# A change to a kernel

A Trainium2 kernel in Tile. Each change is traced through the code before it is run; then its result is given, and at the end why.

## The inputs

From the reference program:

~~~python
D_MODEL = 1024
BATCH = 1
SEQ = 256
DEPTH = 2
CHUNK = 64
EPS = 1e-6
ROPE_BASE = 10000.0
RET_HEADS = 4
RET_DIM = 128
RET_VDIM = 128
ATT_HEADS = 8
ATT_DIM = 64
ATT_LEFT_CHUNKS = 8
REL_CLIP = 128
REL_SIZE = CHUNK - 1 + REL_CLIP + 1
SB_HEADS = 16
SB_DIM = 64
SB_BLOCK = 128
N_EXPERTS = 16
N_GROUPS = 4
TOP_K = 2
D_EXPERT = 512
N_EVEN = (DEPTH + 1) // 2
N_ODD = DEPTH // 2
RET_W = RET_HEADS * RET_DIM
RET_VW = RET_HEADS * RET_VDIM
ATT_W = ATT_HEADS * ATT_DIM
EVEN_IN = 2 * RET_W + 2 * RET_VW + 3 * ATT_W
EVEN_MIX = RET_VW + ATT_W
EVEN_SPLITS = (RET_W, 2 * RET_W, 2 * RET_W + RET_VW, 2 * RET_W + 2 * RET_VW,
               2 * RET_W + 2 * RET_VW + ATT_W, 2 * RET_W + 2 * RET_VW + 2 * ATT_W)
SB_W = SB_HEADS * SB_DIM
ODD_IN = 3 * SB_W
HEAD_DIM = 64
ROPE_DIM = HEAD_DIM // 4
ROPE_THETA = 500000.0
Q_BLOCK = 128
FOX_HEADS = D_MODEL // (2 * HEAD_DIM)
NSA_HEADS = D_MODEL // (2 * HEAD_DIM)
NSA_KV_GROUPS = 2
NSA_HPG = NSA_HEADS // NSA_KV_GROUPS
def setup_inputs(seed=0):
    out = dict(first_inputs(seed))
    for name, value in second_inputs(seed + 1).items():
        if name != "x":
            out[name + "_2"] = value
    return out
def setup_inputs(seed=0):
    import zlib
    import numpy as np
    out = dict(_drawn_inputs(seed))
    spreads = {}
    factors = {'att_q_norm_g': 8.0,
     'att_k_norm_g': 3.837,
     'ev_cmp_pos_k_2': 29.431,
     'ev_cmp_pos_v_2': 4.089,
     'od_lambda_2': 8.0,
     'od_subln_g_2': 64.0,
     'att_rel_bias': 3.241}
    for name, (base, spread) in spreads.items():
        noise = np.random.default_rng([zlib.crc32(name.encode()), seed]).standard_normal(out[name].shape)
        drawn = base * np.exp(spread * noise) if base else spread * noise
        out[name] = __import__('jax').numpy.asarray(drawn.astype(out[name].dtype))
    for name, factor in factors.items():
        out[name] = (out[name] * factor).astype(out[name].dtype)
    return out
~~~

## The kernel

This version passes the check below. Parts that the changes do not touch are left out, as marked.

~~~python
import math
from collections import deque
from contextlib import ExitStack, contextmanager
import numpy as np
import concourse.bass as bass
import concourse.tile as tile
from concourse import mybir
from concourse._compat import with_exitstack
F32 = mybir.dt.float32
F32R = mybir.dt.float32r
BF16 = mybir.dt.bfloat16
I32 = mybir.dt.int32
# ... lines 13 to 17 left out
P = 128
D = 1024
S = 256
# ... lines 21 to 37 left out
_INS = [
    "x", "c", "ada_w", "ada_b", "norm1_g", "norm2_g", "even_w_in", "even_w_out", "att_q_norm_g",
    "att_k_norm_g", "att_rel_bias", "odd_w_in", "odd_w_out", "router_w", "router_b", "exp_w_gate",
    "exp_w_up", "exp_w_down", "mem_2", "positions_2", "sandwich_g_2", "mem_norm_g_2", "ev_w_in_2",
# ... lines 42 to 46 left out
def _pack(parts):
    offs, cols, n = {}, [], 0
    for name, a in parts:
# ... lines 50 to 53 left out
        cols.append(full)
        n += a.shape[1]
    return np.ascontiguousarray(np.concatenate(cols, axis=1)), offs
def shape_constants():
# ... lines 58 to 67 left out
        ("before", np.tile(np.concatenate([np.arange(4)[None, :] > np.arange(4)[:, None],
                                           np.arange(4)[None, :] < np.arange(4)[:, None]], axis=1).reshape(1, 32), (P, 1))),
# ... lines 70 to 72 left out
        ("slots", np.tile(np.arange(1, 257), (P, 1))),
# ... lines 74 to 87 left out
    t = np.arange(S)
# ... lines 89 to 107 left out
class Net:
    def __init__(self, ctx, tc, I, C, ko, fo):
        self.tc, self.nc, self.I, self.C = tc, tc.nc, I, C
# ... lines 111 to 113 left out
        self.gp = en(tc.tile_pool(name="gp", bufs=1))
        self.ring = en(tc.tile_pool(name="ring", bufs=RING))
        self.hl = en(tc.tile_pool(name="hl", bufs=HL))
        self.sp = en(tc.tile_pool(name="sp", bufs=2))
# ... lines 118 to 124 left out
        self.stream, self.split_units, self.raws, self.live, self.hold = deque(), deque(), {}, 0, False
# ... lines 126 to 132 left out
    def phase(self, name, ring=0, shared=False):
# ... lines 134 to 177 left out
    def load(self, src):
        if len(src.shape) == 4:
            raw = self.slot([P, src.shape[2], src.shape[3]])
# ... lines 181 to 183 left out
        return self.fetch(self.slot([P, src.shape[0] // P, src.shape[1]]), src)
    def slot(self, shape):
        pool = self.turn[self.nload % len(self.turn)]
        self.nload += 1
        return pool.tile(shape, F32, tag="hTlo" if pool is self.htp else "w", name="w")
# ... lines 189 to 202 left out
    def plan_rows(self, W, ks=None):
        nk, n = W.shape[0] // P, W.shape[1]
        kr, ku = self.cut_rows(nk, n)
        for k in ks or range(0, nk, ku):
            k1 = k // kr * kr
            self.stream.append((W, (W.tensor.name, W.offset, k1), W[P * k1:P * (k1 + kr), :], (slice(None), slice(k - k1, k - k1 + ku))))
    def plan_cols(self, W):
        for b in range(W.shape[1] // P):
            c0 = 256 * (b // 2)
            self.stream.append((W, (W.tensor.name, W.offset, c0), W[:, c0:c0 + 256],
                                (slice(None), slice(None), slice(128 * (b % 2), 128 * (b % 2) + 128))))
    def plan_out(self, W, order=None, halves=()):
        nk = W.shape[0] // P
        kr = min(nk, 4)
        for k1 in (order or range(0, nk, 2))[::kr // 2]:
            for c in range(2):
                for k0 in range(0, kr, 2):
# ... lines 220 to 222 left out
                    self.stream.append((W, (W.tensor.name, W.offset, k1, c), src,
                                        (slice(None), slice(k0, k0 + 2))))
    def plan_ffn(self, l):
        def raw(w, f):
# ... lines 227 to 231 left out
            self.stream.append((W, (w, l, c0), src, sl))
        for w in ("ffn_wg_2", "ffn_wu_2"):
            for k in (0, 4):
                W = self.I[w][l]
                self.stream.append((W, (w, l, 0), W[:, 0:256], (slice(None), slice(k, k + 4))))
# ... lines 237 to 242 left out
    def plan(self, on):
        I = self.I
# ... lines 245 to 251 left out
        if on("moe0"):
            self.stream.append(None)
# ... lines 254 to 260 left out
        if on("moe1"):
            self.stream.append(None)
# ... lines 263 to 287 left out
    def split_ahead(self, n):
        if self.hold:
            n = 1 if n > AHEAD else self.pre
        while len(self.split_units) < n and self.stream and self.stream[0] is not None \
# ... lines 292 to 295 left out
            self.split_units.append((W, self.wsplit(self.raws[key][sl])))
# ... lines 297 to 333 left out
    def later(self, n, f):
        self.late.append([n, f])
# ... lines 336 to 348 left out
    def along(self, work, rate=1.0):
        self.light.append([work, 0.0, rate])
# ... lines 351 to 380 left out
    def lin_rows(self, hT, W, evac):
# ... lines 382 to 385 left out
        for t in range(2):
            ps = self.bank([P, n], name="lin")
            for k0 in range(0, nk, ku):
                if t == 0:
                    units.append(self.unit(W))
# ... lines 391 to 427 left out
    def hT_tiles(self):
        return (self.htp.tile([P, KD, S], F32R, tag="hThi", name="hThi"),
                self.htp.tile([P, KD, S], F32R, tag="hTlo", name="hTlo"))
# ... lines 431 to 511 left out
    def spread(self, ap, rs, scale=1.0):
        ps = self.bank([P, S], name="rsb")
# ... lines 514 to 516 left out
        R = ap.tile([P, S], F32, name="rsb")
# ... lines 518 to 542 left out
        nc, I = self.nc, self.I
# ... lines 544 to 567 left out
    def biases(self):
        I = self.I
        v = self.sp.tile([P, P], F32, tag="e2", name="v1")
# ... lines 571 to 578 left out
    def vectors(self, ap):
        nc, I = self.nc, self.I
# ... lines 581 to 606 left out
        mk = self.sp.tile([P, 4 * P], F32, tag="e2", name="mk")
# ... lines 608 to 614 left out
    def ada_start(self):
        self.modc, self.moda, self.gate = [], [], {}
        for l in range(2):
            self.modc.append(self.gp.tile([P, 6, 8], F32, name=f"modc{l}"))
            self.moda.append(self.gp.tile([P, 2, 8], F32, name=f"moda{l}"))
# ... lines 620 to 623 left out
    def ada_load(self, n):
        for l, w, half in list(self.ada_todo)[:n]:
            self.ada_raw.extend(self.ada_part(l, w, half, r) for r in range(2))
# ... lines 627 to 630 left out
        nc, I = self.nc, self.I
# ... lines 632 to 684 left out
    def out_start(self, oT, W, ks, parts, order=None):
# ... lines 686 to 728 left out
    def add_gated(self, gate):
        nc = self.nc
        def done(t, ps):
            for c in range(2):
                tmp = self.sp.tile([P, 512], F32, tag="gt" if t else "e2", name="gt2")
# ... lines 734 to 738 left out
    def post_norm(self, ps, t, gbc, rs=None, out=None):
# ... lines 740 to 746 left out
        for c in range(2):
            tmp.append(self.sp.tile([P, 512], F32, tag="e2", name="gt2"))
# ... lines 749 to 793 left out
    def p_T(self, ap, p, bufs=2):
# ... lines 795 to 824 left out
        nc, I = self.nc, self.I
# ... lines 826 to 842 left out
    def mixer0(self):
        nc, I = self.nc, self.I
        W = I["even_w_in"][0]
        fo = self.fo
        with self.phase("m0") as ap:
            oT = ap.tile([P, KD, S], F32R, name="oTh"), ap.tile([P, KD, S], F32R, name="oTl")
# ... lines 849 to 885 left out
            def rotated(dst):
                def evac(t, ps):
                    v = ps.rearrange("p (h two d) -> p h two d", h=4, two=2)
                    t1 = self.sp.tile([P, 4, 2, 64], F32, tag="e1", name="e1")
                    t2 = self.sp.tile([P, 4, 2, 64], F32, tag="e2", name="e2")
# ... lines 891 to 904 left out
            def normed(i, g, scale):
                def evac(t, ps):
# ... lines 907 to 913 left out
                    qn = self.sp.tile([P, 8, 64], F32, tag="e2", name="e2")
                    nc.vector.tensor_tensor(qn, ps.rearrange("p (h d) -> p h d", h=8),
                                            r.unsqueeze(2).to_broadcast([P, 8, 64]), op=ALU.mult)
                    if not att:
                        att["qk"] = self.sp.tile([P, 2, 4, S], F32, tag="xn", name="aqk", bufs=1)
# ... lines 919 to 964 left out
            self.todo.extend([gates, lin(hT, cols(4), normed(0, self.c2[:, 121:122], 0.125)), keys])
# ... lines 966 to 980 left out
            for t in range(2):
# ... lines 982 to 986 left out
                g = self.sp.tile([P, 4, 128], F32, tag="e2", name="e2")
# ... lines 988 to 999 left out
            self.todo.extend([values, self.out_start(oT, I["even_w_out"][0], 6, [(0, 0), (0, 1), (1, 0)])])
# ... lines 1001 to 1017 left out
            def out(j):
                self.need(values)
                o = self.bank([P, S], name="ao")
# ... lines 1021 to 1045 left out
    def moe(self, l):
        nc, I, tc = self.nc, self.I, self.tc
# ... lines 1048 to 1050 left out
        with self.phase(f"moe{l}", MOE_RING, True) as mp:
            self.table("sigmoid_and_others")
            self.pending = None
# ... lines 1054 to 1129 left out
            V.scalar_tensor_tensor(rk, pr, 1.0, pick, op0=ALU.add, op1=ALU.mult)
            pc = self.bank([1, 16], name="pc")
            mm(pc, ones[:, 0:1], pick[:, 0, :], start=True, stop=False)
            mm(pc, ones[:, 0:1], pick[:, 1, :], start=False, stop=True)
            self.warm(WARM[3])
            cnt = mp.tile([1, 8], F32, name="cnt")
            V.tensor_reduce(cnt, pc.rearrange("p (a b) -> p a b", b=2), axis=AX.X, op=ALU.max)
            V.tensor_scalar(cnt[:, 0:FIRST], cnt[:, 0:FIRST], 32.0, None, op0=ALU.add)
            V.tensor_reduce(cnt[:, 0:1], cnt, axis=AX.X, op=ALU.max)
            cnti = mp.tile([1, 8], I32, name="cnti")
            V.tensor_copy(cnti, cnt)
            cs = mp.tile([P, 2, 16], F32, name="cs")
            V.tensor_tensor(cs, sc, pick, op=ALU.mult)
            den = mp.tile([P, 2], F32, name="den")
            V.tensor_reduce(den, cs, axis=AX.X, op=ALU.add)
            V.reciprocal(den, den)
            V.tensor_tensor(cs, cs, den.unsqueeze(2).to_broadcast([P, 2, 16]), op=ALU.mult)
            ch = mp.tile([P, 2, 16], F32R, name="ch")
            cl = mp.tile([P, 2, 16], F32R, name="cl")
            self.split(cs, ch, cl)
            def hot(ps, c0, n):
                m, ohs = 2 * len(ps), []
                io = slots[:, c0:c0 + n].unsqueeze(1).to_broadcast([P, m, n])
                for t in range(2):
                    if m == 4:
                        oh = kept[:, t, :].rearrange("p (e s) -> p e s", e=m)
                    else:
                        oh = mp.tile([P, m, n], F32R, tag=f"oh{m}{t}", name="oh")
                    e = rk[:, t, 2 * ps[0]:2 * ps[0] + m].unsqueeze(2).to_broadcast([P, m, n])
                    V.tensor_tensor(oh, e, io, op=ALU.is_equal)
                    ohs.append(oh.rearrange("p e s -> p (e s)"))
                return ohs
            def gather(oh, hg, k0=0, k1=KD):
                n = hg.shape[2]
                per = min(512 // n, 4)
                for b0 in range(k0, k1, per):
                    ph = self.bank([P, per, n], name="ph")
                    for b in range(per):
                        for i, (t, xx) in enumerate(((0, xh), (0, xl), (1, xh), (1, xl))):
                            pin(mm(ph[:, b, :], xx[:, t, 128 * (b0 + b):128 * (b0 + b) + 128], oh[t],
                                   start=i == 0, stop=i == 3))
                    for b in range(per):
                        k = b0 + b
                        nc.scalar.activation(hg[:, k, :], ph[:, b, :], AF.Identity,
                                             scale=A[:, k:k + 1], bias=B[:, k:k + 1])
            def places(oh, p, r):
                pS = self.bank([P, 256], name="pS")
                pw = self.bank([P, 16], name="pw")
                for t in range(2):
                    self.tr(pS[:, 128 * t:128 * t + 128], oh[t].bitcast(F32))
                    mm(pw, oh[t], ch[:, t, :], start=t == 0, stop=False)
                    mm(pw, oh[t], cl[:, t, :], start=False, stop=t == 1)
                Sm = kept[:, 3 if r else 2, :]
                if not r:
                    ws = mp.tile([P, 1], F32, tag="ws", name="ws", bufs=3)
                else:
                    ws = mp.tile([P, 1], F32, tag="wsa", name="wsa")
                nc.scalar.copy(Sm, pS)
                m = 32 if r else 64
                for i in range(P // m):
                    e = 2 * p + i % 2
                    nc.scalar.copy(ws[m * i:m * i + m, :], pw[m * i:m * i + m, e:e + 1])
                return Sm, ws
            def prepare(p, k1=KD):
                hg = self.sp.tile([P, KD, 256], F32, tag="xn", name="hg", bufs=1)
                self.first = hot((p, p + 1), 0, 64), hg
                gather(*self.first, 0, k1)
            def up(p, W):
                new = p == 0
                if new:
                    prepare(0, 4)
                oh, hg = self.first
                q = slice(128 * (p % 2), 128 * (p % 2) + 128)
                pg = self.bank([P, 512], name="pg")
                pu = self.bank([P, 512], name="pu")
                for w, pp in ((W[0], pg), (W[1], pu)):
                    for k in range(KD):
                        if new and w is W[0] and k == 4:
                            gather(oh, hg, 4, 8)
                        for j in range(2):
# ... lines 1210 to 1216 stand in the diff
                V.tensor_tensor(hd, hd, pu, op=ALU.mult)
                pt = self.bank([P, 4, P], name="hT")
                for k in range(4):
# ... lines 1220 to 1225 stand in the diff
            def scatter(py, t, c, Sm, eh, el):
                mm(py, Sm, eh, start=True, stop=False)
                mm(py, Sm, el, start=False, stop=True)
                xs = self.x[:, t, 512 * c:512 * c + 512]
                V.tensor_tensor(xs, xs, py, op=ALU.add)
            def down(W, hidT, Sm, ws, last=False):
                eo = self.htp.tile([P, 4, 512], F32R, tag="hThi", name="eo")
                po = [self.bank([P, 512], name="po") for c in range(2)]
                for k0 in (0, 2):
                    for c in range(2):
                        for k in range(k0, k0 + 2):
                            for j in range(2):
                                pin(mm(po[c][64 * j:64 * j + 64, :], hidT[:, k, 64 * j:64 * j + 64],
                                       W[2][j][k // 2][:, k % 2, 512 * c:512 * c + 512], start=k == 0, stop=k == 3,
# ... lines 1240 to 1246 stand in the diff
                    cs = slice(512 * c, 512 * c + 512)
                    of = self.sp.tile([P, 512], F32, tag="gt", name="of")
                    V.scalar_tensor_tensor(of, po[c], ws, gate[:, cs], op0=ALU.mult, op1=ALU.mult)
                    if last and c:
                        back(1)
                    nc.scalar.copy(eh[c], of)
                    lo = V.tensor_tensor(el[c], of, eh[c].bitcast(F32), op=ALU.subtract)
                    if last:
                        pin(lo)
                    if last and c == 0:
                        self.table("natural_log_exp_and_others")
                self.pending = back
                if last:
                    back(3)
                    if l:
                        self.split_ahead(PRE)
            def more_up(p, r, W, hidT):
                oh = hot((p,), 32 + 32 * r, 32)
                hg = self.sp.tile([P, KD, 64], F32, tag="e1", name="hga")
                gather(oh, hg)
                pp = self.bank([P, 512], name="pgu")
                for gu in ((0, 1),) if W else ((0,), (1,)):
                    w = W[:2] if W else [weights(src, 512, p, self.spare) if c in gu else None
                                         for c, src in enumerate(("exp_w_gate", "exp_w_up"))]
                    for k in range(KD):
                        for c in gu:
                            for j in range(2):
                                i = 2 * c + j
                                mm(pp[32 * i:32 * i + 32, :], hg[:, k, 32 * j:32 * j + 32], w[c][j][k // 4][:, k % 4, :],
                                   start=k == 0, stop=k == KD - 1, tile_position=(0, 32 * i))
                twice = self.sp.tile([P, 2, 2, 64], F32R, tag="gt", name="ohd")
                for t in range(2):
                    V.tensor_copy(twice[:, t], oh[t].unsqueeze(1).to_broadcast([P, 2, 64]))
                Sm, ws = places([twice[:, t].rearrange("p c s -> p (c s)") for t in range(2)], p, r)
                hd = self.sp.tile([P, 512], F32, tag="gt", name="hda")
                nc.scalar.copy(hd, pp)
                pt = self.bank([P, 4, P], name="hT")
                for k in range(4):
                    self.tr(pt[:, k, :], hd[:, 128 * k:128 * k + 128])
                nc.scalar.activation(hidT, pt[:, :, 0:64], AF.Silu)
                V.tensor_tensor(hidT, hidT, pt[:, :, 64:128], op=ALU.mult)
                return Sm, ws
            def more_down(p, W, hidT, Sm, ws):
                po = self.bank([P, 512], name="po")
                w = W[2] if W else weights("exp_w_down", 256, p, self.spare)
                for k in range(4):
                    for i in range(4):
                        j, c = i % 2, i // 2
                        mm(po[32 * i:32 * i + 32, :], hidT[:, k, 32 * j:32 * j + 32],
                           w[j][k // 2][:, k % 2, 512 * c:512 * c + 512], start=k == 0, stop=k == 3,
                           tile_position=(0, 32 * i))
                of = self.sp.tile([P, 512], F32, tag="gt", name="of")
                for c in range(2):
                    h = slice(64 * c, 64 * c + 64)
                    V.scalar_tensor_tensor(of[h, :], po[h, :], ws[h, :], gate[h, 512 * c:512 * c + 512], op0=ALU.mult,
                                           op1=ALU.mult)
                eh, el = (self.sp.tile([P, 512], F32R, tag="e1", name="eoa") for i in range(2))
                self.split(of, eh, el)
                for c in range(2):
                    h = slice(64 * c, 64 * c + 64)
                    for t in range(2):
                        scatter(self.bank([P, 512], name="py"), t, c, Sm[h, 128 * t:128 * t + 128], eh[h, :], el[h, :])
            def rounds(r):
                with tc.If(left > 32 + 32 * r):
                    for rr, pp in [(1, e) for e in range(FIRST if r == 2 else 0)] + [(r, e) for e in range(8)]:
                        hidT = self.sp.tile([P, 4, 64], F32, tag="e2", name="hidTa")
                        more_down(pp, None, hidT, *more_up(pp, rr, None, hidT))
                    if r < 6:
                        rounds(r + 1)
            engines = (mybir.EngineType.PE, mybir.EngineType.DVE, mybir.EngineType.Activation)
            def weights(src, step, p, into=None):
                w = I[src][l, 2 * p], I[src][l, 2 * p + 1]
                n = w[0].shape[1]
                into = [t.rearrange("p (k n) -> p k n", n=n) for t in into or [self.slot([P, 2048]) for i in range(4)]]
# ... lines 1321 to 1334 stand in the diff
                if p < FIRST:
                    down(W, *up(p, W))
                    continue
                count = nc.values_load(cnti[0:1, p:p + 1], min_val=0, max_val=S, engines=engines)
                hidT = self.sp.tile([P, 4, 64], F32, tag="e2", name="hidTb")
                with tc.If(count > 64):
                    Sm, ws = more_up(p, 1, W, hidT)
# ... lines 1342 to 1347 stand in the diff
        W = I["odd_w_in"][0]
        V, Sc = nc.vector, nc.scalar
        mm = nc.tensor.matmul
        with self.phase("m1", 1) as ap:
            oT = ap.tile([P, KD, S], F32R, name="oTh"), ap.tile([P, KD, S], F32R, name="oTl")
            hT = self.norm_T(self.x, *self.scale_shift(1, 0))
            part = {}
            nuinc = ap.tile([P, P], F32R, name="nuinc")
            nones = ap.tile([P, P], F32R, name="nones")
            def dense(g):
                qkv = self.room()[:, 0:1536].rearrange("p (i b s) -> p i b s", i=3, b=2)
                part[g] = qT, kT, v = [qkv[:, i] for i in range(3)]
                yield from self.lin_rows(hT, W[:, 2048 + 256 * g:2304 + 256 * g], lambda t, ps: self.copy(v[:, t, :], ps))
                yield from self.lin_cols(hT, W[:, 256 * g:256 * g + 256],
                                         lambda b, ps: Sc.activation(qT[:, b, :], ps, AF.Copy, scale=0.125))
                yield from self.lin_cols(hT, W[:, 1024 + 256 * g:1280 + 256 * g], lambda b, ps: self.copy(kT[:, b, :], ps))
            st = {}
            us = self.sp.tile([P, 5, 384], F32R, tag="xn", name="us", bufs=1)
            def scores(j):
                if j % 2 == 0:
                    self.drain()
                    if j < 6:
                        self.todo.append(dense(j // 2 + 1))
                    else:
                        self.todo.append(self.out_start(oT, I["odd_w_out"][0], 6, [(0, 0), (0, 1), (1, 0)]))
                qT, kT, _ = part[j // 2]
                m = j % 2
                zz = [self.bank([P, 384], name="z") for _ in range(2)]
                for os, ks, qs in ((slice(0, 256), slice(0, 128), slice(0, 256)),
                                   (slice(256, 384), slice(128, 256), slice(128, 256))):
                    for b, z in zip((0, 64), zz):
                        pin(mm(z[:, os], kT[b:b + 64, m, ks], qT[b:b + 64, m, qs], start=os.start == 0, stop=False))
                st[j] = []
                for b, z in enumerate(zz):
                    self.add_mask(z, "stick")
                    u = self.sp.tile([P, 384], F32, tag="e1", name="u")
                    V.tensor_scalar(u, z, 60.0, None, op0=ALU.min)
                    Sc.activation(u, u, AF.Exp)
                    Sc.activation(u, u, AF.Ln, bias=1.0)
                    V.tensor_tensor(u, u, z, op=ALU.max)
                    uh = ap.tile([P, 384], F32R, tag="uh", name="uh", bufs=4)
                    ul = us[:, (2 * j + b) % 5, :]
                    self.split(u, uh, ul)
                    st[j].append((z, uh, ul))
            def sums(j):
                for b, (z, *uu) in enumerate(st[j]):
                    for u in uu:
                        mm(z[:, 0:256], nuinc, u[:, 0:256], start=False, stop=False, skip_group_check=True)
                        mm(z[:, 128:256], nones, u[:, 256:384], start=False, stop=False, skip_group_check=True)
                        mm(z[:, 256:384], nuinc, u[:, 256:384], start=False, stop=u is uu[1], skip_group_check=True)
                    a = ap.tile([P, 384], F32, tag="a", name="a", bufs=2)
                    Sc.activation(a, z, AF.Exp)
                    st[j][b] = a
            def out(j):
                o, v = self.bank([P, 256], name="so"), part[j // 2][2]
                for os, t, as_ in ((slice(0, 256), 0, slice(0, 256)), (slice(128, 256), 1, slice(256, 384))):
                    for b, a in enumerate(st[j]):
                        vs = slice(128 * (j % 2) + 64 * b, 128 * (j % 2) + 64 * b + 64)
                        mm(o[64 * b:64 * b + 64, os], v[:, t, vs], a[:, as_], start=t == 0, stop=t == 1,
                           tile_position=(0, 64 * b))
                self.finish(oT, o, j)
                self.ready = j + 1
            pin = self.tc.keep_in_program_order
            first = self.sp.tile([P, 2, P], F32, tag="e2", name="sums")
            pin(nc.gpsimd.dma_start(first, self.C["sums"][:, P:].rearrange("p (i q) -> p i q", i=2)))
            self.run(dense(0))
            self.flush()
            self.along(self.ada(8, True), ADA1)
            pin(V.tensor_copy(nones, first[:, 0, :]))
            pin(V.tensor_copy(nuinc, first[:, 1, :]))
            for i in range(10):
                for lag, step in ((0, scores), (2, out), (1, sums)):
                    if 0 <= i - lag < 8:
                        step(i - lag)
                        self.fill(2.2)
            self.drain()
            self.settle()
            self.router(1)
            self.out_end(self.add_gated(self.gate[1, 2]), False)
    def rope_setup(self):
        nc = self.nc
        V = nc.vector
        with self.tc.tile_pool(name="rp", bufs=1) as rp:
# ... lines 1431 to 1445 left out
            for nm, ph in (("cos2", 0.25), ("sin2", 0.0)):
# ... lines 1447 to 1459 left out
                self.trig.append(o)
    def rope_rows(self, view, t, nh):
# ... lines 1462 to 1464 left out
        a = self.sp.tile([P, 4, nh, 8], F32, tag="e2", name="rope")
# ... lines 1466 to 1471 left out
    def mixer2(self):
        nc, I = self.nc, self.I
        V, Sc, G = nc.vector, nc.scalar, nc.gpsimd
        mm = nc.tensor.matmul
        W = I["ev_w_in_2"][0]
        with self.phase("m2") as ap:
# ... lines 1478 to 1486 left out
            nqT = ap.tile([P, 4, S], F32, name="nqT")
            kT2 = ap.tile([P, 2, S], F32, name="kT2")
# ... lines 1489 to 1492 left out
            fall = ap.tile([72, S], F32R, name="fall")
# ... lines 1494 to 1504 left out
            def dense(g):
                c0 = 256 * g
                if not fx:
                    fx["qk"] = self.sp.tile([P, 2, 4, S], F32, tag="xn", name="fqk", bufs=1)
# ... lines 1509 to 1544 left out
            def forget():
# ... lines 1546 to 1555 left out
                pg = self.bank([72, S], name="fall")
# ... lines 1557 to 1562 left out
            def compressed():
# ... lines 1564 to 1594 left out
                for nm in "kv":
# ... lines 1596 to 1601 left out
                    part.append(self.sp.tile([P, P], F32, tag="e2", name="cpart"))
# ... lines 1603 to 1624 left out
                rep = self.sp.tile([P, 2, 4, 16], F32, tag="e2", name="rep")
# ... lines 1626 to 1652 left out
                pt = self.bank([P, S], name="csT")
# ... lines 1654 to 1669 left out
            def nout(i):
                m, br = i // 2, i % 2
                if br == 0:
                    cz["o"] = self.bank([P, S], name="no")
# ... lines 1674 to 1699 left out
            def out(j):
                o = self.bank([P, S], name="fo")
# ... lines 1702 to 1711 left out
            oT = ap.tile([P, KD, S], F32R, name="oTh"), ap.tile([P, KD, S], F32R, name="oTl")
            self.ready = 0
            self.todo.extend([first, second,
# ... lines 1715 to 1720 left out
    def mixer3(self):
        nc, I = self.nc, self.I
        V, Sc, G = nc.vector, nc.scalar, nc.gpsimd
        mm = nc.tensor.matmul
        W = I["od_w_in_2"][0]
        lam_init = 0.8 - 0.6 * math.exp(-0.3 * 1)
        with self.phase("m3") as ap:
# ... lines 1728 to 1744 left out
            def dense(g):
                qT = ap.tile([P, 2, S], F32, tag="qT", name="qT", bufs=2)
                kT = ap.tile([P, 2, S], F32, tag="kT", name="kT", bufs=2)
# ... lines 1748 to 1765 left out
            def scores(h):
                if h % 2 == 0:
                    self.drain()
                    if h < 6:
                        self.todo.append(dense(h // 2 + 1))
                    else:
                        self.todo.append(self.out_start(oT, I["od_w_out_2"][0], 6, [(0, 0), (0, 1), (1, 0)]))
# ... lines 1773 to 1776 left out
                for br in range(2):
# ... lines 1778 to 1781 left out
                    st[h].append((p, sm))
# ... lines 1783 to 1789 left out
            def out(h):
# ... lines 1791 to 1800 left out
                def turn():
                    ps = self.bank([P, S], name="trr")
# ... lines 1803 to 1811 left out
            oT = ap.tile([P, KD, S], F32R, name="oTh"), ap.tile([P, KD, S], F32R, name="oTl")
# ... lines 1813 to 1834 left out
    def cross(self, l):
        nc, I = self.nc, self.I
        V, Sc = nc.vector, nc.scalar
        mm = nc.tensor.matmul
        with self.phase(f"ca{l}") as ap:
            kT, v = self.kv[:, 0], self.kv[:, 1]
            qT = ap.tile([P, 2, S], F32, name="qT")
            keys = self.memory_keys(l)
            hT, fs = self.norm_raw(ap, self.sand(l, 2),
                               (ap.tile([P, KD, S], F32R, name="hTh"), ap.tile([P, KD, S], F32R, name="hTl")),
                                   lambda t, hT: (next(keys), next(keys)))
            self.run(keys)
            oT = ap.tile([P, 2, S], F32R, name="oTh"), ap.tile([P, 2, S], F32R, name="oTl")
# ... lines 1848 to 1857 left out
            self.todo.extend([values, self.out_start(oT, I["ca_wo_2"][l], 0, [])])
# ... lines 1859 to 1900 left out
    def ffn(self, l, out=None):
        nc, I = self.nc, self.I
        V, Sc = nc.vector, nc.scalar
        mm = nc.tensor.matmul
        with self.phase(f"ff{l}", 2) as ap:
# ... lines 1906 to 1908 left out
            def rows(t, hT):
                units.extend(self.unit(W) for W in (wg, wg, wu, wu) if t == 0)
                pairs.append(self.bank([P, 2, 256], name="pr"))
# ... lines 1912 to 1926 left out
            fh = ap.tile([P, 2, S], F32R, name="fh")
            fl = ap.tile([P, 2, S], F32R, name="fl")
# ... lines 1929 to 1940 left out
            def up(f):
# ... lines 1942 to 1948 left out
                if not rsb:
                    rsb.append(self.spread(ap, rs))
# ... lines 1951 to 1989 left out
def tile_net(ctx, tc, I, C, ko, fo, out, stages=None):
    nc = tc.nc
    net = Net(ctx, tc, I, C, ko, fo)
    on = lambda s: stages is None or s in stages
# ... lines 1994 to 2044 left out
    arrays, I = {}, {}
# ... lines 2046 to 2048 left out
        I[name] = nc.dram_tensor(f"in_{name}", a.shape, mybir.dt.from_np(a.dtype), kind="ExternalInput").ap()
# ... lines 2050 to 2059 left out
~~~

## The check

Each version is built for the chip and then run in the instruction-level simulator with its race detector on. The run must end, and the outputs must be finite and agree with the reference within bounds. A version can fail by a data race, a semaphore race, a deadlock, NaN or inf, wrong values, a read of memory that it has not written, or a refusal by the build. The simulator fills memory that was never written with NaN and refuses most reads of bytes that still belong to an earlier tile. Tile gives a tile its slot at its first write; tiles of one tag take their slots in the order in which the code first writes them, while other ready work may be reordered; a deadlock over slots is found when the kernel is built. The race detector takes semaphore waits and drains, with what follows from them, as order. Queue order serves between TensorE's matmuls and transposes, except in the row-tile case below; on another engine it does not order a compute instruction's write after an earlier compute instruction's read, whatever the distance. It also counts as data races, when nothing orders them, two engines on one PSUM bank and 32-partition quadrant, reads included; two matmuls from different row tiles of one tiling mode into one bank and quadrant; and two Pool instructions in which different Q7 cores both read or both write the same 16 partitions, the cores being counted from each operand's start partition. A wait on an engine's compute instruction covers its earlier compute instructions. Most reads of SBUF or PSUM bytes last written under another tensor's name are refused, padding included.

## Change 1, to the kernel above

~~~diff
--- before.py
+++ after.py
@@ -1210,7 +1210,7 @@
                             pin(mm(pp[64 * j:64 * j + 64, :], hg[:, k, q][:, 64 * j:64 * j + 64], w[j][k // 4][:, k % 4, :],
                                    start=k == 0, stop=k == KD - 1, tile_position=(0, 64 * j)))
                 if self.pending:
-                    self.pending()
+                    self.pending(2)
                 Sm, ws = places([oh[t][:, q] for t in range(2)], p, 0)
                 hd = self.sp.tile([P, 512], F32, tag="e1", name="hd")
                 nc.scalar.activation(hd, pg, AF.Silu)
@@ -1220,6 +1220,8 @@
                     self.tr(pt[:, k, :], hd[:, 128 * k:128 * k + 128])
                 hidT = self.sp.tile([P, 4, P], F32, tag="e2", name="hidT")
                 V.tensor_copy(hidT, pt)
+                if self.pending:
+                    self.pending(2)
                 if p in (1, 3, 5):
                     prepare(p + 1)
                 return hidT, Sm, ws
@@ -1240,7 +1242,7 @@
                                        tile_position=(0, 64 * j)))
                 eh, el = [eo[:, c, :] for c in range(2)], [eo[:, 2 + c, :] for c in range(2)]
                 order = [(c, t) for c in range(2) for t in range(2)]
-                def back(n=4):
+                def back(n):
                     for c, t in [order.pop(0) for i in range(n)]:
                         scatter(self.bank([P, 512], name="py"), t, c, Sm[:, 128 * t:128 * t + 128], eh[c], el[c])
                 for c in range(2):
@@ -1321,14 +1323,20 @@
                 cut = [(j, k0) for k0 in range(0, w[0].shape[0], step) for j in range(2)]
                 t = [self.fetch(raw, w[j][k0:k0 + step, :]) for raw, (j, k0) in zip(into, cut)]
                 return t[0::2], t[1::2]
+            def first_two(p):
+                return [weights("exp_w_gate", 512, p), weights("exp_w_up", 512, p)]
+            def rest():
+                nonlocal left
+                W.extend(first_two(6))
+                self.spare = [self.slot([P, 2048]) for i in range(4)]
+                left = nc.values_load(cnti[0:1, 0:1], min_val=0, max_val=2 * S, engines=engines + (mybir.EngineType.SP,))
+                rounds(2)
+            left, W = None, []
             for p in range(8):
-                W = [weights("exp_w_gate", 512, p), weights("exp_w_up", 512, p)]
-                self.spare = [self.slot([P, 2048]) for i in range(4)]
-                if p == 7:
-                    left = nc.values_load(cnti[0:1, 0:1], min_val=0, max_val=2 * S,
-                                          engines=engines + (mybir.EngineType.SP,))
-                    rounds(2)
-                W.append(weights("exp_w_down", 256, p, self.spare))
+                if p != 6:
+                    W = first_two(p)
+                    self.spare = None
+                W = W[-2:] + [weights("exp_w_down", 256, p, self.spare)]
                 if p == 7:
                     self.turn, self.nload = [self.ring] * RING, 0
                     self.resume()
@@ -1342,6 +1350,8 @@
                 own = up(p, W)
                 with tc.If(count > 64):
                     more_down(p, W, hidT, Sm, ws)
+                if p == 5:
+                    rest()
                 down(W, *own, p == 7)
     def mixer1(self):
         nc, I = self.nc, self.I
~~~

### Trace

1. The diff, hunk by hunk.
   - Hunk 1 (`up`): `self.pending()` becomes `self.pending(2)`, ahead of `places`. It touches `py` banks, `Sm`, `eo` and `self.x`.
   - Hunk 2 (`up`): a second `self.pending(2)` after `V.tensor_copy(hidT, pt)`, touching the same buffers.
   - Hunk 3: `back(n=4)` loses its default.
   - Hunk 4: `first_two` and `rest` are added. For p = 6 the gate/up weights and the spare tiles come from `rest()`. For other p the down weights take new slots. `left` and `W` are initialised before the loop.
   - Hunk 5: `rest()` runs at p = 5, between the `If(count > 64)` block and `down`.

2. Counts of `back`. `order` holds (0,0), (0,1), (1,0), (1,1). For p = 0, `self.pending` is None, so both tests skip. In `up(1)`, the first call pops (0,0), (0,1) and the second pops (1,0), (1,1), so the list is empty. `down(1)` then installs a new closure. For p = 7, `down` calls `back(1)` and `back(3)`, which sums to 4. No pop comes from an empty list, because `up` runs once per p and `moe` resets `self.pending = None`. No printed caller uses the default any more.

3. When does the first call read its operands? `self.pending(2)` in `up(1)` reads the `Sm` returned by `up(0)`, plus `eh[0]` and `el[0]`. `places` for p = 1 has not been traced yet, so column half c = 0 is scattered with pair 0's matrix. This half is correct.

4. What does the second call read? It runs after `Sm, ws = places([oh[t][:, q] for t in range(2)], p, 0)`. Inside `places`: `Sm = kept[:, 3 if r else 2, :]`, then `nc.scalar.copy(Sm, pS)`. With r = 0 the index is 2 for every p. The name `Sm` is a view into `kept`, not a new tile, whereas `ws` has its own `bufs=3`. The closure `back` from `down(0)` holds the view `kept[:, 2, :]`.

5. By hand for p = 1:
   - `places(…, 0, 0)` wrote S0 into `kept[:, 2, :]` during `up(0)`.
   - `up(1)` calls `pending(2)`, and two scatters read S0 for t = 0, 1 of c = 0.
   - `places(…, 1, 0)` copies S1 over the same 256 columns.
   - The second `pending(2)` issues `mm(py, Sm, eh…)` for (1,0) and (1,1), with `Sm[:, 0:128]` and `Sm[:, 128:256]` now holding S1 and `eh[1]`, `el[1]` still holding pair 0's expert outputs.

   Tile tracks accesses in traced order, so the copy waits for the earlier reads and the later matmuls wait for the copy. That makes the stale pairing deterministic, not a race.

6. Could the values be the same anyway? S0 is the transposed one-hot of token rank against slot for experts 0 and 1, built from `rk[:, t, 2 * ps[0]:…]` through `hot`. S1 is that for experts 2 and 3. Tokens routed to 2 and 3 would receive outputs of 0 and 1 in columns 512 to 1023 of `self.x`, and tokens of 0 and 1 would lose theirs. The weights `ws` and the gate are already folded into `eh`, so nothing masks the error.

7. Middle and last trips. For p = 4, `down(3)`'s second half uses S4. For p = 7, `down(6)`'s second half uses S7. `down(7)` runs `back(1)` and `back(3)` itself before any later `places`, so only it is right. Seven of eight pairs are wrong in half the columns, in both MoE layers. The data are finite, and all 256 columns of `kept[:, 2, :]` were written, so neither NaN nor a refused read follows from this.

8. Is `eo` safe? The closure's `eo` has tag `hThi`. The second call comes before `down(p)` allocates the next `eo`, so the order of release and allocation is kept. The `py` banks are fresh tiles, each full-array 128-row matmul group starting and stopping within `scatter`. No two row tiles meet in one bank.

9. Names in hunks 4 and 5. `rest` declares `nonlocal left`, and `left, W = None, []` in `moe` binds it. `W.extend(...)` at p = 5 makes W five long, and `down` still takes `W[2]`, the p = 5 down weights. At p = 6 `W[-2:]` is gate and up of pair 6, and the down weights fill `self.spare`. `rounds` reads `left` after the load and `self.spare` after it is set. At p = 7, `into or [...]` takes four new slots for None. Twelve slots per pair are still taken, so over the pairs `nload` advances alike. This requires `FIRST` to be at most 5; its definition is left out.

10. Does `rest()` hold too many slots? In `rest()` the p = 5 down weights (4 slots) are still to be read by `down(5)`, gate/up of pair 6 take 8, and the spare takes 4 inside `rounds`. That is 16 live slots of 8 KiB. The old order needed 12. With fewer than 16 entries the spare's first write would wait on `down(5)`, which is traced after it, and unless `down(5)` can be ordered ahead of the block, the build would find a deadlock. `RING`, `MOE_RING` and the body of `phase` are left out, so the total cannot be formed and this stays open.

11. Small tiles across `rest()`. `own` holds one `e2` tile (`hidT`). `hidTb` is last read in `more_down` before `rest()`, so the second `e2` slot is free for each `hidTa` in turn, given allocation from the free pool. `rounds` uses `kept[:, 3, :]` with r ≥ 1, so S5 in index 2 survives. `hot((p,), …)` has m = 2 and writes the `oh2` tiles, so the prepared one-hot of pairs 6 and 7 in `kept[:, 0:2]` survives. `hga` uses `e1`, not the `xn` tile of `self.first`. The early rounds add into `self.x` but gather from `xh` and `xl`, so the sums only change order.

12. Weighing. The riskiest structural access is the spare in `rest()`, which rests on unseen counts. The certain fault is the second `pending(2)`: `nc.scalar.copy(Sm, pS)` overwrites `kept[:, 2, :]` between the two halves of each scatter. The forecast is that the kernel builds and ends, with finite outputs that carry misrouted expert results in columns 512 to 1023. A slot deadlock is the lesser possibility.

Verdict before the run: it gives wrong values (chance of passing: 3 in 100).

### Result

The version deadlocked.

~~~text
DeadlockException: Deadlock detected!
Tile w_10411 (needed by I-10415, InstDMACopy from kernel.py::190) is waiting for a slot of tag 'w' (without tag= or offset=, a tile's tag is its name) of pool 'ring' (bufs=5); all of that tag's slots are held by w_3115, w_3116, w_3401, w_3402, w_3403.
Tile w_10409 (needed by I-10413, InstDMACopy from kernel.py::190) is waiting for a slot of tag 'w' (without tag= or offset=, a tile's tag is its name) of pool 'x0' (bufs=3); all of that tag's slots are held by w_3113, w_3114, w_3404.
Tile hidTa_3435 (needed by I-3434, BassTileConditionalBlock from kernel.py::1312) is waiting for a slot of tag 'e2' of pool 'sp' (bufs=2); only 1 of that tag's slots is held (by hidT_3303), but this control-flow block can't start until as many are free as its body uses.
If the tiles on a line above must be live at the same time, raise bufs= for their tag or give some of them another tag.
  line 2066, in kernel: with tile.TileContext(nc, schedule_with_timeline_sim=True) as tc:
~~~

## Trying a fix

The block at I-3434 is the `If` of `rounds(2)`. It needs two free `e2` slots, since `hidTa` turns over in both, but `hidT_3303` holds one. That tile is `own` of pair 5, read by `down(5)`, traced after `rest()`; so the block waits for a reader behind it. Step 11 counted one free slot as enough. By the numbering, `w_3113` to `w_3116` are likely pair 5's down weights, also read by `down(5)`, and `w_10409`, `w_10411` likely pair 7's loads behind them. Hunk 5's place for `rest()` set this off. `down(5)` can come first; another slot for `hidT` would cost space. Steps 4 and 5 name a second fault, the overwritten `Sm`: `places` must follow both calls of `pending(2)` and precede `prepare`, which rewrites the one-hot.

~~~diff
--- before.py
+++ after.py
@@ -1212,5 +1212,4 @@
                 if self.pending:
                     self.pending(2)
-                Sm, ws = places([oh[t][:, q] for t in range(2)], p, 0)
                 hd = self.sp.tile([P, 512], F32, tag="e1", name="hd")
                 nc.scalar.activation(hd, pg, AF.Silu)
@@ -1223,4 +1222,5 @@
                 if self.pending:
                     self.pending(2)
+                Sm, ws = places([oh[t][:, q] for t in range(2)], p, 0)
                 if p in (1, 3, 5):
                     prepare(p + 1)
@@ -1351,7 +1351,7 @@
                 with tc.If(count > 64):
                     more_down(p, W, hidT, Sm, ws)
+                down(W, *own, p == 7)
                 if p == 5:
                     rest()
-                down(W, *own, p == 7)
     def mixer1(self):
         nc, I = self.nc, self.I
~~~

After `down(5)` neither `hidT` nor pair 5's down weights have a reader left, so both `e2` slots can be free. Twelve weight tiles then remain, as at the passing kernel's block: gate, up and spare. The pending `eo` and `kept[:, 2, :]` cross the block, also as before. With `places` after the second scatter half, each half meets its own matrix. The changed order of PSUM banks and an unseen slot count are the remaining risks; passing is likely. Chance of passing: 83 in 100.

The patched version passed the check.

The pass confirms that the order `down(5)`, then `rest()`, builds, and that the outputs agree with the reference; the patched version was not run on a chip. The patch cures the fault for the check. It gives up the place of `rest()` between `up` and `down` at p = 5, but keeps both scatter halves. The move of `places` was not tested alone, and the `w` attributions remain inferred. The message shows that `hidT_3303` was still held when the build stopped; what kept the matmuls of `down(5)` from being ordered ahead of the block may depend on `bank`, whose body is left out.

## Why change 1 failed

A control-flow block starts only when as many slots of a tag are free as its body uses for tiles first written inside it. The message states that rule, and the trip-by-trip `hidTa` line sets the count. Before the change `rounds(2)` ran at p = 7 ahead of `up(7)`, when no `hidT` awaited its `down`.

The second fault's rule: a deferred closure that holds a view reads what the buffer holds when it is called.

On a chip. The build stops while the instructions are being ordered, so no program exists and nothing reaches a chip.

On a chip. The build stops while the instructions are being ordered, so no program exists and nothing reaches a chip.

The trace in hindsight. Step 11 went wrong: "the second `e2` slot is free for each `hidTa` in turn, given allocation from the free pool". It assumed that a `tc.If` whose tiles take slots one at a time can start with one slot free. `bufs=2`, the `hidTa` line inside the loop, and `rest()` placed between `up` and `down` were all printed.

Step 10 left open that the spare's first write would wait on `down(5)`. The `w` tiles that the message shows waiting have much later numbers, likely of pair 7's loads, so it does not bear that out. The pass alone cannot decide it, since the patched version puts `down(5)` ahead of the block as well.

Step 12's forecast that the kernel builds was therefore false. The fault of steps 4 to 7, `kept[:, 2, :]` overwritten between the two `pending(2)` calls, follows from the code, but no run of the failing version reached it. The patched version does not have it.

To carry over. When a tile is written before a control-flow block and last read after it, count for each tag the slots the block's whole body uses for tiles first written inside it, and check that this many are free at its start beside the tiles live across it.
